# A change to a kernel

A Trainium2 kernel in raw Bass. Each change is traced through the code before it is run; then its result is given, and at the end why.

## The inputs

From the reference program:

~~~python
D_MODEL = 1024
BATCH = 1
SEQ = 256
DEPTH = 1
D_MIX = D_MODEL
MLSTM_WIDTH = D_MIX // 2
MLSTM_HEADS = 4
MLSTM_HEAD_DIM = MLSTM_WIDTH // MLSTM_HEADS
MLSTM_CHUNK = 64
CONV_WIDTH = 4
POOL_WIDTH = D_MIX - MLSTM_WIDTH
POOL_WINDOWS = (2, 4, 8, 16)
POOL_GROUPS = len(POOL_WINDOWS)
POOL_GROUP_DIM = POOL_WIDTH // POOL_GROUPS
N_IN = 4 * MLSTM_WIDTH + 2 * MLSTM_HEADS + POOL_WIDTH
N_EXPERTS = 32
TOP_K = 4
D_FF = D_MODEL
SWIGLU_LIMIT = 7.0
SWIGLU_ALPHA = 1.702
EXPERT_BLOCK = 128
EPS = 1e-5
FOX_HEADS = 8
FOX_HEAD_DIM = 128
FOX_WIDTH = FOX_HEADS * FOX_HEAD_DIM
FOX_BLOCK = 128
GDN_HEADS = 8
GDN_HEAD_K = 128
GDN_HEAD_V = 128
GDN_K_WIDTH = GDN_HEADS * GDN_HEAD_K
GDN_V_WIDTH = GDN_HEADS * GDN_HEAD_V
GDN_CONV = 4
GDN_CONV_CH = 2 * GDN_K_WIDTH + GDN_V_WIDTH
GDN_CHUNK = 64
D_FF_2 = 2816
FFN_CONV = 3
EPS_2 = 1e-6
D_IN = sum(IN_SIZES)
_drawn_inputs = setup_inputs
def setup_inputs(seed=0):
    out = dict(first_inputs(seed))
    for name, value in second_inputs(seed + 1).items():
        if name != "x":
            out[name + "_2"] = value
    return out
def setup_inputs(seed=0):
    import zlib
    import numpy as np
    out = dict(_drawn_inputs(seed))
    spreads = {}
    factors = {'ig_b': 64.0, 'b_gate': 8.0, 'b_up': 8.0, 'b_down': 8.0, 'gdn_norm_2': 3.723}
    for name, (base, spread) in spreads.items():
        noise = np.random.default_rng([zlib.crc32(name.encode()), seed]).standard_normal(out[name].shape)
        drawn = base * np.exp(spread * noise) if base else spread * noise
        out[name] = __import__('jax').numpy.asarray(drawn.astype(out[name].dtype))
    for name, factor in factors.items():
        out[name] = (out[name] * factor).astype(out[name].dtype)
    return out
~~~

## The kernel

This version passes the check below. Parts that the changes do not touch are left out, as marked.

~~~python
from contextlib import ExitStack
import numpy as np
import concourse.bass as bass
from concourse import mybir
F32 = mybir.dt.float32
F32R = mybir.dt.float32r
I32 = mybir.dt.int32
U32 = mybir.dt.uint32
ALU = mybir.AluOpType
ACT = mybir.ActivationFunctionType
AX = mybir.AxisListType
P = 128
D = 1024
S = 256
NT = S // P
KC = D // P
SLOTS = 6
PIECE = 4096
# ... lines 19 to 24 left out
class Ring:
    def __init__(self, sem, tag, buf, first=0, slots=SLOTS):
        self.buf, self.slots = buf, slots
        self.loaded = [sem(f"{tag}_loaded{s}") for s in range(slots)]
        self.first = first
# ... lines 30 to 35 left out
    def load(self, eng, g, dst, src):
        eng.dma_start(dst, src).then_inc(self.loaded[g % self.slots], 16)
    def landed(self, pe, g):
        pe.wait_ge(self.loaded[g % self.slots], 16 * (self.nth(g) + 1))
class Banks:
# ... lines 41 to 48 left out
        for key in keys:
# ... lines 50 to 53 left out
    def claim(self, pe, key):
        b, n = self.at[key]
        if n > 0:
            pe.wait_ge(self.free[b], n)
        return self.ps[:, b, :]
    def filled(self, last, key):
        last.then_inc(self.full[self.at[key][0]], 1)
    def take(self, eng, key):
        b, n = self.at[key]
        eng.wait_ge(self.full[b], n + 1)
        return self.ps[:, b, :]
    def release(self, last, key):
        last.then_inc(self.free[self.at[key][0]], 1)
    def moved(self, eng, key):
        b, n = self.at[key]
        eng.wait_ge(self.free[b], n + 1)
    def done(self, eng, key):
        self.take(eng, key)
class Units:
    BUFS = 4
# ... lines 74 to 80 stand in the diff
        for q, key in enumerate(keys):
            self.units.append((g, kind, q, key))
    def raw(self, u):
        g, kind, q, _ = self.units[u]
        p = self.ring.slot(g)
        if kind == "columns":
            return p.rearrange("p (c n) -> p c n", c=KC)[:, :, q * P:(q + 1) * P]
        if kind == "up":
# ... lines 89 to 92 left out
    def unnamed(self, u):
        return sum(self.units[w][3] is None for w in range(u + 1))
    def used(self, eng, u):
        key = self.units[u][3]
        if key is None:
            eng.wait_ge(self.sem("unit_used"), self.used_before + self.unnamed(u))
        else:
            self.banks.done(eng, key)
    def finish(self, last, u):
        key = self.units[u][3]
        if key is None:
            last.then_inc(self.sem("unit_used"), 1)
        else:
            self.banks.filled(last, key)
    def ahead(self, eng, who, n):
        for u in range(self.emitted.get(who, 0), min(n + self.BUFS, len(self.units))):
            self.emitted[who] = u + 1
            g, _, q, _ = self.units[u]
            hi = self.buf(self.high, u).rearrange("p (c n) -> p c n", c=KC)
            lo = self.buf(self.low, u).rearrange("p (c n) -> p c n", c=KC)
            if who == "high":
                if u >= self.BUFS:
                    self.used(eng, u - self.BUFS)
                eng.wait_ge(self.ring.loaded[g % self.ring.slots], landed_c(g))
                eng.copy(hi, self.raw(u)).then_inc(self.sem("high_split"), 1)
            elif who == ("low0", "low1")[u % 2]:
                eng.wait_ge(self.sem("high_split"), self.before["high"] + u + 1)
                eng.tensor_tensor(lo, self.raw(u), hi.bitcast(F32), ALU.subtract).then_inc(self.sem(who + "_split"), 1)
    def high_ready(self, pe, u):
        pe.wait_ge(self.sem("high_split"), self.before["high"] + u + 1)
    def ready(self, pe, u):
        pe.wait_ge(self.sem("low%d_split" % (u % 2)), self.before["low%d" % (u % 2)] + u // 2 + 1)
    def freed(self, sp, g):
        for who in (0, 1):
            n = sum(w[0] <= g for w in self.units[who::2])
            sp.wait_ge(self.sem("low%d_split" % who), self.before["low%d" % who] + n)
# ... lines 129 to 134 stand in the diff
        self.at = {"high": {}, "low0": {}, "low1": {}}
        self.emitted = {}
    def plan(self, g, kind, keys):
        for q, key in enumerate(keys):
            self.units.append((g, kind, q, key))
    def raw(self, u):
        g, kind, q, _ = self.units[u]
        p = self.ring.slot(g)
        if kind == "columns":
            return p.rearrange("p (c n) -> p c n", c=KC)[:, :, q * P:(q + 1) * P]
        return p[:, q * D:(q + 1) * D].rearrange("p (c n) -> p c n", c=2)
    def part(self, which, u):
        return which[:, u % self.BUFS, :].rearrange("p (c n) -> p c n", c=KC if self.units[u][1] == "columns" else 2)
    def hi(self, u):
        return self.part(self.high, u)
    def lo(self, u):
# ... lines 151 to 153 left out
    def unnamed(self, u):
        return sum(self.units[w][3] is None for w in range(u + 1))
    def made(self, who, what, ins):
        self.at[who][what] = len(self.at[who]) + 1
        ins.then_inc(self.sem(who + "_split"), 1)
    def wait(self, eng, who, what):
        eng.wait_ge(self.sem(who + "_split"), self.at[who][what])
    def ahead(self, eng, who, n):
        for u in range(self.emitted.get(who, 0), min(n, len(self.units))):
            self.emitted[who] = u + 1
            if who == "high":
                if u >= self.BUFS:
                    key = self.units[u - self.BUFS][3]
                    if key is None:
                        eng.wait_ge(self.sem("unit_used"), self.unnamed(u - self.BUFS))
# ... lines 169 to 172 left out
            elif who == self.maker(u):
                self.wait(eng, "high", u)
                self.made(who, u, eng.tensor_tensor(self.lo(u), self.raw(u), self.hi(u).bitcast(F32), ALU.subtract))
    def high_ready(self, pe, u):
        self.wait(pe, "high", u)
    def ready(self, pe, u):
        self.wait(pe, self.maker(u), u)
    def finish(self, last, u):
        key = self.units[u][3]
        if key is None:
            last.then_inc(self.sem("unit_used"), 1)
        else:
            self.banks.filled(last, key)
class Chain:
    def __init__(self, eng, sem, n=0):
        self.eng, self.sem, self.n = eng, sem, n
    def __call__(self, ins):
        self.n += 1
        ins.then_inc(self.sem, 1)
        self.wait()
    def mark(self, ins):
        self.n += 1
        ins.then_inc(self.sem, 1)
    def wait(self):
        self.eng.wait_ge(self.sem, self.n)
# ... lines 198 to 200 left out
def bcast(ap, n):
    return ap.unsqueeze(2).to_broadcast([ap.shape[0], ap.shape[1], n])
def build(nc, A, out):
    top = ExitStack()
    sems = {}
    def sem(name):
        if name not in sems:
            sems[name] = top.enter_context(nc.semaphore(name))
        return sems[name]
    def sb(name, shape, dt=F32, stack=None):
        return (stack or top).enter_context(nc.sbuf_tensor(name, shape, dt))
    with top:
        ps = top.enter_context(nc.psum_tensor("ps", [P, 8, 512], F32))
        ring01 = sb("ring01", [P, 2, PIECE])
# ... lines 215 to 220 stand in the diff
        tri = sb("tri", [P, P])
        ones = sb("ones", [P, 2 * P])
        sel = sb("sel", [8, 8, P], F32R)
# ... lines 224 to 226 left out
        prm1 = sb("prm1", [P, P])
        prm2 = sb("prm2", [P, P])
# ... lines 229 to 233 left out
        with ExitStack() as first:
            sb("spare_first", [P, PIECE], stack=first)
            hTh_first = sb("hTh_first", [P, KC, S], F32R, first)
        spare = sb("spare", [P, 2, PIECE], stack=ab)
# ... lines 238 to 252 left out
        ring = Ring(sem, "ringA", (ring01, ring25), first=5)
        pieces = Pieces(sem, ring, extra, spare, last_spare)
        banks = Banks(sem, "bankA", ps)
        k = Kit(nc, sem, ident, ones, stat, x, xn, hT)
        splits = Splits(sem, ring, banks, high_first, low_first)
        with ExitStack() as a:
            phase_a(nc, A, sem, lambda n, s, dt=F32: sb(n, s, dt, a), ring, banks, k, locals())
        ringC = Ring(sem, "ringC", (ring01,), slots=2)
        banksC = Banks(sem, "bankC", ps)
        with ExitStack() as b:
            phase_b(nc, A, sem, lambda n, s, dt=F32: sb(n, s, dt, b), ring, banks, locals())
        ab.close()
        high = sb("high", [P, Units.BUFS, D], F32R)
        low = sb("low", [P, Units.BUFS, D], F32R)
        hTh = sb("hTh", [P, KC, S], F32R)
        hTl = sb("hTl", [P, KC, S], F32R)
        units = Units(sem, ringC, banksC, high, low, splits)
# ... lines 270 to 281 left out
P1 = dict(norm1_g=0, norm2_g=8, head_norm_g=16, pool_scale=20, conv_w=24)
P2 = dict(norm_mix_2=0, norm_ffn_2=8, gdn_norm_2=16, gdn_conv_w_2=17)
class Kit:
    def __init__(self, nc, sem, ident, ones, stat, x, xn, hT):
        self.nc, self.sem, self.ident, self.ones, self.stat = nc, sem, ident, ones, stat
        self.x, self.xn, self.hT = x, xn, hT
# ... lines 288 to 301 left out
    def squares_of(self, act, t, h, n, junk):
        c = slice(h * D // 2, (h + 1) * D // 2)
        i = 4 * n + 2 * h + t
        act.activation(junk[:, t, c], self.x[:, t, c], ACT.Square, accum_out=self.stat[:, i:i + 1])\
            .then_inc(self.sem("norm_squares"), 1)
# ... lines 307 to 310 left out
    def squares(self, act, tag, n, junk, before=None):
# ... lines 312 to 320 left out
    def scale(self, v, chain, tag, n, eps, order=None):
# ... lines 322 to 330 left out
    def row_root(self, act, tag, n, t):
# ... lines 332 to 335 left out
        act.activation(c, r, ACT.Sqrt, bias=c, scale=1.0 / D).then_inc(self.sem("norm_root"), 1)
# ... lines 337 to 346 left out
    def row_scale(self, v, chain, tag, n, t, order=None):
# ... lines 348 to 378 left out
    def evacuate(self, v, banks, tag, g, pairs=range(KC // 2)):
# ... lines 380 to 391 left out
class Pieces:
# ... lines 393 to 397 left out
    LATE = (47, 71, 95)
    def __init__(self, sem, ring, extra, spare, last_spare):
        self.loaded = ring.loaded + [sem("extra_loaded%d" % s) for s in range(2)]
        self.spare_loaded = sem("spare_loaded")
        self.before = [ring.nth(EXPERT + s) for s in range(SLOTS)] + [0, 0]
        self.places = [ring.slot(EXPERT + s) for s in range(SLOTS)] + [extra[:, s, :] for s in range(2)]
        self.spare = [spare[:, 0, :], spare[:, 1, :], last_spare[:, :]]
    def is_spare(self, n, first):
        return first and n in self.LATE
# ... lines 407 to 416 left out
    def load(self, sp, A, n, e, first=False):
        m, h = n % self.PER // 2, n % 2
        sp.dma_start(self.place(n, first), A[("w_gate", "w_up", "w_down")[m]][0][bass.ds(e, 1), h * 512:(h + 1) * 512, :]
                     .rearrange("a (p c) n -> p (a c n)", p=P)).then_inc(self.arrival(n, first), 16)
    def landed(self, pe, n, rnd):
        first = rnd is None
        s, per_round = self.at(n, first), self.ROUND * self.PER // self.SLOTS
        if self.is_spare(n, first):
            pe.wait_ge(self.spare_loaded, 16 * self.SPARE)
        elif first:
            pe.wait_ge(self.loaded[s], 16 * (self.before[s] + 1 + self.nth(n, first) // self.SLOTS))
        else:
            pe.wait_ge(self.loaded[s], 16 * (self.before[s] + 1 + self.nth(n, first) // self.SLOTS) + 16 * per_round * rnd)
        return self.place(n, first).rearrange("p (c n) -> p c n", c=4)
# ... lines 431 to 437 left out
        bank = banks.take(v, (tag, c // 2))
        v.wait_ge(k.sem(tag + "_high"), c // 2 * 2 + 2)
        last = v.scalar_tensor_tensor(low[:, c, :], bank[:, c % 2 * S:(c % 2 + 1) * S], g[:, c:c + 1],
                                      high[:, c, :].bitcast(F32), ALU.mult, ALU.subtract)
# ... lines 442 to 445 left out
def high_parts(k, act, banks, tag, g, high):
    for c in range(KC):
        bank = banks.take(act, (tag, c // 2))
        act.activation(high[:, c, :], bank[:, c % 2 * S:(c % 2 + 1) * S], ACT.Copy, scale=g[:, c:c + 1])\
# ... lines 450 to 455 left out
def phase_a(nc, A, sem, sb, ring, banks, k, env):
    x, xn, hT, ident, tri, ustrict, ones, sel = (env[n] for n in "x xn hT ident tri ustrict ones sel".split())
    prow1, prow2, prm1, prm2, slot, iota_cap, passes, f8, e4, iota_e, fold = (
        env[n] for n in "prow1 prow2 prm1 prm2 slot iota_cap passes f8 e4 iota_e fold".split())
# ... lines 460 to 465 stand in the diff
        return (extra if of is None else of)[:, slot, at:at + n].rearrange("p (%s) -> p %s" % (" ".join(names), " ".join(names)),
                                                   **dict(zip(names, shape)))
    part_sums = sb("part_sums", [P, S])
    qkT = part(0, 0, 8, S)
    rows = part(1, 0, 10, S)[0:4]
# ... lines 471 to 483 stand in the diff
    den = sb("den", [P, NT, NH])
    bst = sb("bst", [P, NT * NH, 6])
    mv = sb("mv", [P, NT * NH, 2])
# ... lines 487 to 497 left out
    cnt = sb("cnt", [1, NE])
    cm = sb("cm", [1, 4])
    w_in, w_out = A["w_in"][0], A["w_out"][0]
# ... lines 501 to 506 stand in the diff
        else:
            n = 2 * (g == K_)
            splits.plan(g, "columns", (None, (name, n), None, (name, n + 1)))
    banks.plan("prm1", *[("n1", j) for j in range(4)], "gr", "gates", *[("qk", j) for j in range(4)],
# ... lines 511 to 517 stand in the diff
    with nc.Block() as block:
        @block.sync
        def _(sp):
            sp.dma_start(x[:, :, :], A["x"][0].rearrange("(t p) d -> p t d", p=P)).then_inc(sem("x_in"), 16)
            for name, n in (("norm1_g", 8), ("norm2_g", 8), ("head_norm_g", 4), ("pool_scale", 4)):
                sp.dma_start(prow1[P1[name]:P1[name] + n, :],
# ... lines 524 to 531 left out
            for j, c0 in enumerate(IN_COLS):
                ring.load(sp, Q_ + j, piece(Q_ + j), w_in[:, c0:c0 + 512].rearrange("(c p) n -> p c n", p=P))
            for n in range(2):
                if n == 1:
                    banks.done(sp, ("qk", 1))
                ring.load(sp, OUT0 + n, piece(OUT0 + n),
                          w_out[:, n * 512:(n + 1) * 512].rearrange("(c p) n -> p c n", p=P))
                if n == 0:
# ... lines 540 to 543 left out
                    sp.dma_start(prow2[17:113, :], A["gdn_conv_w_2"][0].rearrange("i (c p) -> (i c) p", p=P))\
                        .then_inc(sem("prow2_in"), 16)
                    sp.dma_start(wr[:, :, :].rearrange("p (k c) n -> p k c n", k=2),
                                 A["w_router"][0].rearrange("(k p c) n -> p k c n", k=2, c=4)).then_inc(sem("wr_in"), 16)
# ... lines 548 to 556 stand in the diff
                pieces.load(sp, A, n, n // 6, True)
        @block.scalar
        def _(act):
# ... lines 560 to 562 left out
            k.squares(act, "n1", 0, hT[:, :, :].rearrange("p (t c) n -> p t (c n)", t=NT))
            k.root(act, "n1", 0)
            for j in range(4):
                if j == 3:
                    splits.ahead(act, "high", 1)
                banks.moved(act, ("n1", j))
                splits.made("high", ("hT", j), act.copy(hTh[:, 2 * j:2 * j + 2, :], hT[:, 2 * j:2 * j + 2, :]))
            bank = banks.take(act, "gr")
            banks.release(act.copy(part_sums[:, :], bank[:, 0:S]), "gr")
# ... lines 572 to 578 left out
            splits.ahead(act, "high", 7)
            act.wait_ge(sem("nm"), 1)
            act.activation(rows[:, EM, :], rows[:, NM, :], ACT.Exp).then_inc(sem("em"), 1)
            for j, ahead in enumerate((9, 10, 12, 14)):
                banks.moved(act, ("qk", j))
                act.activation(qkT[:, 2 * j:2 * j + 2, :], qkT[:, 2 * j:2 * j + 2, :], ACT.Silu)\
                    .then_inc(sem("qk_silu"), 1)
                splits.ahead(act, "high", ahead)
# ... lines 587 to 590 left out
            for j in range(2):
                splits.ahead(act, "high", 16 + j)
                bank = banks.take(act, ("u", j))
# ... lines 594 to 617 stand in the diff
                bank = banks.take(act, ("n2", j))
                for c in (2 * j, 2 * j + 1):
                    last = act.activation(hT[:, c, :], bank[:, (c % 2) * S:(c % 2 + 1) * S], ACT.Copy,
                                          scale=env["g2"][:, c:c + 1])
                banks.release(last, ("n2", j))
            banks.done(act, "gates")
            bank = banks.take(act, "lg")
            banks.release(act.copy(part_sums[:, :], bank[:, 0:S]), "lg")
# ... lines 626 to 630 left out
        def _(g):
# ... lines 632 to 663 left out
            src = uT
            for n in range(4):
                dst = (pa, pb)[n % 2]
                w = 1 << n
                chain.mark(g.tensor_tensor(dst[:, n:, w:], src[:, n:, w:], src[:, n:, :S - w], ALU.add))
                chain(g.tensor_copy(dst[:, n:, 0:w], src[:, n:, 0:w]))
# ... lines 670 to 675 stand in the diff
            def conv(j):
                bank = banks.take(v, ("qk", j))
                for i in range(4):
                    for c in (2 * j, 2 * j + 1):
                        o = (c % 2) * S
                        w = prm1[:, 24 + 8 * (3 - i) + c:25 + 8 * (3 - i) + c]
# ... lines 682 to 686 left out
                        if i < 3:
                            chain.mark(last)
                    if i < 3:
                        chain.wait()
# ... lines 691 to 700 left out
            for j in range(4):
                splits.wait(v, "high", ("hT", j))
                splits.made("low0", ("hT", j), v.tensor_tensor(hTl[:, 2 * j:2 * j + 2, :], hT[:, 2 * j:2 * j + 2, :],
                                                              hTh[:, 2 * j:2 * j + 2, :].bitcast(F32), ALU.subtract))
# ... lines 705 to 746 left out
            splits.ahead(v, "low0", 14)
# ... lines 748 to 755 left out
            splits.ahead(v, "low0", 15)
            v.wait_ge(sem("decay_masked"), NT)
            for h in range(NH):
                bank = banks.take(v, ("sc", h))
                v.tensor_tensor(DT[:, 0, h, :], bank[:, 0:S], DT[:, 0, h, :], ALU.mult)
# ... lines 761 to 766 stand in the diff
                    pair = bank[:, 0:2 * (P + 1)].rearrange("p (h d) -> p h d", h=2)
                    dd = den[:, j, 2 * hp:2 * hp + 2]
                    em = ccol[:, 8 + 4 * j + 2 * hp:8 + 4 * j + 2 * hp + 2].unsqueeze(2)
# ... lines 770 to 777 left out
                    for h in range(2):
                        n = j * NH + 2 * hp + h
                        chain.mark(v.bn_stats(bst[:, n, :], hm[:, j, 2 * hp + h, :]))
            chain.wait()
            for n in range(NT * NH):
# ... lines 783 to 788 stand in the diff
                v1 = hm[:, n // NH, n % NH, :]
                chain.mark(v.tensor_scalar(v1, v1, mv[:, n, 0:1], rs[:, n:n + 1], ALU.subtract, ALU.mult))
            chain.wait()
            for t in range(NT):
                banks.moved(v, ("o", t))
# ... lines 794 to 803 stand in the diff
            for t in range(NT):
                for n in range(2):
                    bank = banks.take(v, ("out", n, t))
# ... lines 807 to 813 left out
            k.evacuate(v, banks, "n2", env["g2"], (0, 2))
# ... lines 815 to 822 left out
            chain.wait()
            for t in range(NT):
                chain.mark(v.max_index(i8[:, t, :], v8[:, t, :], lg[:, t, :]))
            chain.wait()
            chain(v.tensor_copy(f8[:, :, :], i8[:, :, :]))
            v.tensor_scalar(f8[:, :, 7:8], v8[:, :, 0:1], -1.0, None, ALU.mult).then_inc(sem("v8neg"), 1)
            for q in range(TOPK):
# ... lines 830 to 839 left out
                if q < TOPK - 1:
                    chain.wait()
            v.wait_ge(sem("e4"), NT)
            chain(v.reciprocal(es[:, :], es[:, :]))
            v.tensor_tensor(e4[:, :, :], e4[:, :, :], bcast(es[:, :], TOPK), ALU.mult).then_inc(sem("top_gates"), 1)
# ... lines 845 to 864 left out
        def _(pe):
# ... lines 866 to 891 left out
            def feature_major(u, key, between=None):
                bank = banks.claim(pe, key)
                for i in range(2):
                    out = bank[:, i * S:(i + 1) * S]
                    hi, lo = splits.hi(u + i), splits.lo(u + i)
                    splits.high_ready(pe, u + i)
                    for c in range(KC):
                        if u == i == 0 and c % 2 == 0:
                            splits.wait(pe, "high", ("hT", c // 2))
                        pe.matmul(out, hi[:, c, :], hTh[:, c, :], start=c == 0, stop=False)
                    for c in range(KC):
                        if u == i == 0 and c % 2 == 0:
                            splits.wait(pe, "low0", ("hT", c // 2))
# ... lines 905 to 911 left out
            def token_major(u, name):
                pair = [banks.claim(pe, (name, t)) for t in range(NT)]
                for q in range(4):
                    hi, lo = splits.hi(u + q), splits.lo(u + q)
# ... lines 916 to 975 left out
            for g in range(4):
                if g % 2 == 0:
                    bank = banks.claim(pe, ("pool", g // 2))
                last = pe.matmul(bank[:, (g % 2) * S:(g % 2 + 1) * S], pool_w[:, g, :], inv[:, g, :],
                                 start=True, stop=True)
# ... lines 981 to 997 stand in the diff
                for i in range(2):
                    for t in range(NT):
                        c = 2 * j + i
# ... lines 1001 to 1017 stand in the diff
            k.row_transposes(pe, banks, "n2", 1)
            pe.wait_ge(sem("wr_in"), 32)
            few_columns("lg", wr, "n2")
# ... lines 1021 to 1042 left out
            gather_rows(pe, banks.ps[:, ROWS_BANK, :], env["pick"], xn).then_inc(banks.full[ROWS_BANK], 1)
# ... lines 1044 to 1050 left out
def phase_b(nc, A, sem, sb, ring, banks, env):
    x, xn, ident, ones, prm1, slot, gate, iota_cap, passes, btab, f8, e4, iota_e, fold = (
        env[n] for n in "x xn ident ones prm1 slot gate iota_cap passes btab f8 e4 iota_e fold".split())
# ... lines 1054 to 1071 left out
    first = list(banks.uses)
    def bank_claim(pe, use, i):
        b, nth = use
        pe.wait_ge(banks.free[b], first[b] + uses[b] * i + nth)
        return banks.ps[:, b, :]
    def bank_take(eng, use, i):
        b, nth = use
        eng.wait_ge(banks.full[b], first[b] + uses[b] * i + nth + 1)
        return banks.ps[:, b, :]
    def bank_moved(eng, use, i):
        b, nth = use
        eng.wait_ge(banks.free[b], first[b] + uses[b] * i + nth + 1)
    def bank_done(eng, use, n):
        b, nth = use
        eng.wait_ge(banks.full[b], first[b] + uses[b] * (n - 1) + nth + 1)
    def bank_full(last, use):
        last.then_inc(banks.full[use[0]], 1)
    def bank_free(last, use):
        last.then_inc(banks.free[use[0]], 1)
    def total(t, h):
        return banks.ps[:, SUM + 2 * t + h, :]
    def passes_of(eng):
        eng.wait_ge(sem("passes"), 2)
        return eng.value_load(passes[0:1, 0:1], min_val=1, max_val=S // CAP)
    with nc.Block() as block:
# ... lines 1097 to 1128 left out
        def _(v):
# ... lines 1130 to 1142 left out
            def weights(q):
# ... lines 1144 to 1146 left out
                chain.wait()
# ... lines 1148 to 1155 left out
            def picks(e, p):
                for t in range(NT):
                    v.tensor_scalar(pick[:, t, :], iota_cap[:, 0, :], slot[:, t, bass.ds(e, 1)],
                                    pass0[:, bass.ds(p, 1)], ALU.subtract, ALU.is_equal).then_inc(sem("picks"), 1)
# ... lines 1160 to 1191 left out
            for t in range(NT):
                for h in range(2):
# ... lines 1194 to 1198 left out
                    v.tensor_tensor(x[:, t, c], total(t, h), env["gain"][:, c], ALU.mult).then_inc(sem("gained"), 1)
                v.wait_ge(sem("gained"), 2)
                chain.mark(v.bn_stats(half_stats[:, t, :], x[:, 0, t * 512:(t + 1) * 512]))
            chain.wait()
# ... lines 1203 to 1211 left out
            chain.wait()
# ... lines 1213 to 1215 left out
        def _(act):
# ... lines 1217 to 1223 left out
            with act.Fori(0, steps) as i:
                bank_moved(act, GATE, i)
                act.activation(sg[:, :], gt[:, :], ACT.Sigmoid, scale=1.702).then_inc(sem("sig"), 1)
# ... lines 1227 to 1243 left out
            act.wait_ge(sem("norm_mean"), env["k"].nth("nm"))
            act.activation(stat[:, 14:16], stat[:, 14:16], ACT.Sqrt).then_inc(sem("norm_root"), 1)
        @block.tensor
        def _(pe):
# ... lines 1248 to 1258 left out
            def scatter_before(i, final=False):
                pe.wait_ge(banks.free[G_T], first[G_T] + uses[G_T] * i)
                pe.wait_ge(banks.free[DN], first[DN] + i)
# ... lines 1262 to 1350 left out
def plan_units(units):
    g = 0
    def piece(kind, keys):
        nonlocal g
        units.plan(g, kind, keys)
        g += 1
# ... lines 1357 to 1372 left out
def columns(pe, units, banks, u, keys, xh, xl, before=None, as_they_come=False):
    for q in range(4):
# ... lines 1375 to 1377 left out
        wh = units.buf(units.high, u + q)
        wl = units.buf(units.low, u + q)
# ... lines 1380 to 1396 left out
def rows(pe, units, banks, u, keys, xh, xl, before=None):
    bank = [banks.claim(pe, key) for key in keys]
    for q in range(4):
        if before:
            before(q)
        wh = units.buf(units.high, u + q).rearrange("p (c n) -> p c n", c=2)
        wl = units.buf(units.low, u + q).rearrange("p (c n) -> p c n", c=2)
# ... lines 1404 to 1419 left out
def rows_in_turn(pe, units, banks, u, keys, xh, xl):
    for t in range(NT):
        bank = banks.claim(pe, keys[t])
        a = slice(t * P, (t + 1) * P)
        for kc in range(KC):
# ... lines 1425 to 1427 left out
            wh = units.buf(units.high, u + q)[:, c * 512:(c + 1) * 512]
            wl = units.buf(units.low, u + q)[:, c * 512:(c + 1) * 512]
# ... lines 1430 to 1445 left out
def phase_c(nc, A, sem, sb, ring, banks, k, env):
    x, xn, hT, ident, tri, ones, sel, prm2, units, hTh, hTl, yf, yg, prm1, prow1, prow2, stat = (
        env[n] for n in "x xn hT ident tri ones sel prm2 units hTh hTl yf yg prm1 prow1 prow2 stat".split())
# ... lines 1449 to 1508 left out
    flat = hT[:, :, :].rearrange("p (t c) n -> p t (c n)", t=NT)
    with nc.Block() as block:
# ... lines 1511 to 1527 left out
        def _(act):
# ... lines 1529 to 1535 left out
            act.copy(wg2_high, wg2).then_inc(sem("wg2_high"), 1)
# ... lines 1537 to 1540 left out
            def gate_rows():
# ... lines 1542 to 1557 left out
                act.copy(row_high[:, GC:BETA + 1, :], rowp[:, :, :]).then_inc(sem("row_high"), 1)
                act.copy(row_high[:, NEGC, :], temp[:, TB, :]).then_inc(sem("row_high"), 1)
# ... lines 1560 to 1565 left out
            for hg in range(2):
                u0 = UNITS_GROUP * hg
                for w in range(3):
                    if hg and w == 1:
                        delta_high(0)
                    for j in range(2):
# ... lines 1572 to 1577 left out
                        part = gT[:, w, 2 * j:2 * j + 2, :]
                        act.activation(part, part, ACT.Silu).then_inc(sem("g_silu"), 1)
# ... lines 1580 to 1670 left out
        def _(g):
# ... lines 1672 to 1677 left out
            for l in range(LEVELS):
                if l == 1:
                    g.wait_ge(sem("low0_split"), units.before["low0"] + 1)
# ... lines 1681 to 1695 left out
            chain.wait()
# ... lines 1697 to 1720 left out
        def _(v):
            chain = Chain(v, sem("dveC"))
            c1, r1, r2 = (stat[:, i:i + 2] for i in (8, 10, 14))
            for t in range(NT):
                v.tensor_scalar(xn[:, t, :], x[:, t, :], r2[:, t:t + 1], None, ALU.mult).then_inc(sem("norm_scaled"), 1)
# ... lines 1726 to 1730 left out
            v.tensor_tensor(wg2_low, wg2, wg2_high.bitcast(F32), ALU.subtract).then_inc(sem("wg2_low"), 1)
# ... lines 1732 to 1759 left out
            def conv(w, name, hg, halves=(0, 1)):
                for j in halves:
                    units.ahead(v, "low0", UNITS_GROUP * hg + 4 * w + 2 * j + 2)
                    bank = banks.take(v, (name, hg, j))
                    for i in range(4):
# ... lines 1765 to 1775 left out
                        if i < 3:
                            chain.wait()
# ... lines 1778 to 1786 left out
            for hg in range(2):
# ... lines 1788 to 1793 left out
                if hg == 0:
                    v.wait_ge(sem("row_high"), 2)
                    v.tensor_tensor(row_low[:, GC:BETA + 1, :], rowp[:, :, :], row_high[:, GC:BETA + 1, :].bitcast(F32),
                                    ALU.subtract).then_inc(sem("row_low"), 1)
                    v.tensor_tensor(row_low[:, NEGC, :], temp[:, TB, :], row_high[:, NEGC, :].bitcast(F32),
                                    ALU.subtract).then_inc(sem("row_low"), 1)
# ... lines 1800 to 1813 left out
                for j in range(4):
                    v.wait_ge(sem("ss_root"), 4 * hg + j + 1)
                    part = gT[:, j // 2, 2 * (j % 2):2 * (j % 2) + 2, :].rearrange("p h s -> p (h s)")
# ... lines 1817 to 1888 left out
                chain.wait()
# ... lines 1890 to 1897 left out
        def _(pe):
# ... lines 1899 to 1905 left out
            def gate_columns():
                pe.wait_ge(sem("wg2_low"), 1)
                bank = banks.claim(pe, "rt")
                for c in range(KC):
                    wh, wl = wg2_high[:, c, :], wg2_low[:, c, :]
# ... lines 1911 to 2080 left out
def phase_e(nc, A, sem, sb, ring, banks, k, env):
    x, hT, ident, ones, prm2, prow1, prow2, units, hTh, hTl, yf, yg = (
        env[n] for n in "x hT ident ones prm2 prow1 prow2 units hTh hTl yf yg".split())
# ... lines 2084 to 2086 left out
    part = sb("part", [P, 2, 512])
# ... lines 2088 to 2092 left out
    def flat(ap, n, j):
        return ap[:, 4 * n + 2 * j:4 * n + 2 * j + 2, :].rearrange("p h s -> p (h s)")
    with nc.Block() as block:
# ... lines 2096 to 2104 left out
        def _(act):
            for n in range(2):
# ... lines 2107 to 2119 left out
                for j in range(2):
                    units.ahead(act, "high", u0 + 12 + 2 * j + 2)
                    act.wait_ge(sem("mixed"), 2 * n + j + 1)
                    act.copy(flat(mix_high, n, j), part[:, j, :]).then_inc(sem("mix_high"), 1)
# ... lines 2124 to 2138 left out
        def _(v):
            def ahead(n):
                units.ahead(v, "low0", n)
            for n in range(2):
# ... lines 2143 to 2150 left out
                for j in range(2):
# ... lines 2152 to 2157 left out
                    v.tensor_tensor(part[:, j, :], part[:, j, :], sgg[:, j, :], ALU.add).then_inc(sem("mixed"), 1)
                for j in range(2):
                    v.wait_ge(sem("mix_high"), 2 * n + j + 1)
                    v.tensor_tensor(flat(mix_low, n, j), part[:, j, :], flat(mix_high, n, j).bitcast(F32),
                                    ALU.subtract).then_inc(sem("mix_low"), 1)
# ... lines 2163 to 2200 left out
def phase_d(nc, A, out, sem, sb, ring, banks, k, env):
    x, xn, hT, ident, prm2, prow1, prow2, units, hTh, hTl = (
        env[n] for n in "x xn hT ident prm2 prow1 prow2 units hTh hTl".split())
# ... lines 2204 to 2210 left out
    UD = U0 + 4 * NUP
# ... lines 2212 to 2214 left out
    with nc.Block() as block:
# ... lines 2216 to 2233 left out
        def _(act):
            flat = hT[:, :, :].rearrange("p (t c) n -> p t (c n)", t=NT)
# ... lines 2236 to 2309 left out
        def _(pe):
# ... lines 2311 to 2313 left out
            def down(c, t, n):
                a = slice(t * P, (t + 1) * P)
                wh = units.buf(units.high, UD + c)[:, n * 512:(n + 1) * 512]
                wl = units.buf(units.low, UD + c)[:, n * 512:(n + 1) * 512]
# ... lines 2318 to 2356 left out
~~~

## The check

Each version is built for the chip and then run in the instruction-level simulator with its race detector on. The run must end, and the outputs must be finite and agree with the reference within bounds. A version can fail by a data race, a semaphore race, a deadlock, NaN or inf, wrong values, a read of memory that it has not written, or a refusal by the build. The simulator fills memory that was never written with NaN and refuses most reads of bytes that still belong to an earlier tile.

## Change 1, to the kernel above

~~~diff
--- before.py
+++ after.py
@@ -74,7 +74,7 @@
     def __init__(self, sem, ring, banks, high, low, splits):
         self.sem, self.ring, self.banks, self.high, self.low = sem, ring, banks, high, low
         self.before = {who: len(splits.at[who]) for who in splits.at}
-        self.used_before = splits.unnamed(len(splits.units) - 1)
+        self.used_before = splits.unnamed(len(splits.units) - 1) + splits.OUT_PAIRS
         self.units = []
         self.emitted = {}
     def plan(self, g, kind, keys):
@@ -129,6 +129,8 @@
 class Splits:
     BUFS = 3
     BY_ONE = (4, 6, 8, 10, 12)
+    OUT_PAIRS = 2
+    OUT_LOW0 = ((0, 3), (1, 2), (1, 1))
     def __init__(self, sem, ring, banks, high, low):
         self.sem, self.ring, self.banks, self.high, self.low = sem, ring, banks, high, low
         self.units = []
@@ -215,6 +217,7 @@
         x = sb("x", [P, NT, D])
         with ExitStack() as first:
             hTl_first = sb("hTl_first", [P, KC, S], F32R, first)
+            yTl_first = sb("yTl_first", [P, KC, S], F32R, first)
         xn = sb("xn", [P, NT, D])
         hT = sb("hT", [P, KC, S])
         ident = sb("ident", [P, P])
@@ -460,6 +463,7 @@
     pieces, extra, spare = env["pieces"], env["extra"], env["spare"]
     W = NH * P
     hTh, hTl = env["hTh_first"], env["hTl_first"]
+    yTh, yTl = hTh, env["yTl_first"]
     def part(slot, at, *shape, of=None):
         n = int(np.prod(shape))
         names = "abc"[:len(shape)]
@@ -471,13 +475,12 @@
     pool_w = part(1, 10 * S, 4, P, of=spare)
     wg = part(1, 12 * S, KC, 32, of=spare)
     tcount = part(1, 13 * S, S, of=spare)
-    yT = part(0, 0, KC, S, of=spare)
     vext = part(0, KC * S, NT, NH, P + 1, of=spare)
     og = part(1, 12 * S, NT, W)
     pa = part(1, 0, 4, S)
     pb = part(1, 4 * S, 4, S)
     inv = part(1, 8 * S, 4, S)
-    uT = yT[:, 0:4, :]
+    uT = part(0, 0, 4, S, of=spare)
     DT = part(0, 8 * S, NT, NH, S)
     hm = qkT[:, 0:4, :].rearrange("p (t a) (b d) -> p t (a b) d", t=NT, b=2)
     sel_plain = part(1, 12 * S, 8, P)[0:8]
@@ -501,6 +504,29 @@
     IN_COLS = [0, W, 2 * W, 4 * W + 2 * NH, 3 * W]
     Q_, K_, V_, U_, O_, OUT0, OUT1 = range(5, 12)
     splits = env["splits"]
+    def out_pair(n, q):
+        two = lambda tile: tile.rearrange("p (c n) -> p c n", c=2)
+        flat = lambda tile: two(tile.rearrange("p c n -> p (c n)"))
+        if (n, q) == (0, 2):
+            return flat(hTl[:, 0:4, :]), flat(hTl[:, 4:8, :])
+        if (n, q) == (1, 1):
+            return flat(yTh[:, 4:8, :]), flat(yTl[:, 4:8, :])
+        b = {(0, 3): 2, (1, 2): 0, (1, 3): 1, (0, 0): 2, (0, 1): 0, (1, 0): 1}[n, q]
+        return two(splits.high[:, b, :]), two(splits.low[:, b, :])
+    def out_raw(n, q):
+        return piece(OUT0 + n)[:, 2 * q:2 * q + 2, :]
+    def out_pair_used(eng, i):
+        eng.wait_ge(sem("unit_used"), splits.unnamed(len(splits.units) - 1) + i + 1)
+    def out_high(act, n, q):
+        ring.landed(act, OUT0 + n)
+        splits.made("high", ("out", n, q), act.copy(out_pair(n, q)[0], out_raw(n, q)))
+    def out_low(eng, n, q):
+        who = "low0" if (n, q) in Splits.OUT_LOW0 else "low1"
+        hi, lo = out_pair(n, q)
+        splits.wait(eng, "high", ("out", n, q))
+        splits.made(who, ("out", n, q), eng.tensor_tensor(lo, out_raw(n, q), hi.bitcast(F32), ALU.subtract))
+    LOW0_UNITS = 4 + 20 - len(Splits.BY_ONE)
+    LOW1_UNITS = len(Splits.BY_ONE)
     for g, name in ((Q_, "qk"), (K_, "qk"), (V_, "v"), (U_, "u"), (O_, "o")):
         if name in ("v", "o"):
             splits.plan(g, "rows", (None, None, None, (name, 1)))
@@ -511,7 +537,7 @@
                "cols", ("mb", 0), ("mb", 1), ("v", 0), ("v", 1), *[("sc", h) for h in range(NH)],
                ("u", 0), ("u", 1), ("o", 0), ("o", 1), *[("num", j, hp) for j in range(NT) for hp in range(2)],
                ("pool", 0), ("pool", 1),
-               ("out", 0, 0), ("out", 0, 1), ("out", 1, 0), ("ym", 0), ("ym", 1), ("out", 1, 1), "prm2",
+               ("out", 0, 0), ("out", 0, 1), ("out", 1, 0), ("out", 1, 1), ("ym", 0), ("ym", 1), "prm2",
                *[("n2", j) for j in range(4)], "lg", "lgt", "rk")
     def piece(g):
         return ring.slot(g).rearrange("p (c n) -> p c n", c=KC)
@@ -548,9 +574,14 @@
                     sp.dma_start(brt[:, :], A["b_router"].to_broadcast([P, NE])).then_inc(sem("wr_in"), 16)
             sp.dma_start(env["g2"][:, :].rearrange("p (k c) -> p k c", k=2),
                          A["norm2_g"][0].rearrange("(k p c) -> p k c", k=2, c=4)).then_inc(sem("g2_in"), 16)
-            for n, use in ((0, ("qk", 3)), (1, ("v", 1)), (2, ("u", 1)), (3, ("o", 1)), (Pieces.LATE[2], ("o", 1)), (Pieces.LATE[1], ("pool", 1)),
-                           (6, ("ym", 1)), (7, ("ym", 1)), (4, ("out", 0, 1)), (5, ("out", 1, 1)), (Pieces.LATE[0], ("out", 1, 1))):
-                banks.done(sp, use)
+            for n, use in ((0, ("qk", 3)), (1, ("v", 1)), (2, ("u", 1)), (3, ("o", 1)), (Pieces.LATE[0], ("pool", 1)),
+                           (6, ("ym", 1)), (7, ("ym", 1)), (4, None), (5, None), (Pieces.LATE[1], ("out", 1, 1)),
+                           (Pieces.LATE[2], ("out", 1, 1))):
+                if use is not None:
+                    banks.done(sp, use)
+                else:
+                    sp.wait_ge(sem("low0_split"), LOW0_UNITS + (1 if n == 4 else 3))
+                    sp.wait_ge(sem("low1_split"), LOW1_UNITS + (4 if n == 4 else 5))
                 if n == Pieces.LATE[2]:
                     for m, name in enumerate(("b_gate", "b_up", "b_down")):
                         sp.dma_start(env["btab"][32 * m:32 * m + 32, :], A[name][0]).then_inc(sem("btab_in"), 16)
@@ -594,24 +625,39 @@
                 last = act.copy(uT[:, 2 * j:2 * j + 2, :], bank.rearrange("p (c t) -> p c t", c=2))
                 banks.release(last, ("u", j))
             splits.ahead(act, "high", 20)
+            act.wait_ge(sem("unit_used"), splits.unnamed(17))
+            out_high(act, 0, 3)
+            act.wait_ge(sem("unit_used"), splits.unnamed(18))
+            out_high(act, 1, 2)
             for t in range(NT):
                 bank = banks.take(act, ("o", t))
                 last = act.activation(og[:, t, :], bank, ACT.Sigmoid)
                 banks.release(last, ("o", t))
-            for g in range(4):
-                if g % 2 == 0:
-                    bank = banks.take(act, ("pool", g // 2))
-                last = act.activation(yT[:, 4 + g, :], bank[:, (g % 2) * S:(g % 2 + 1) * S], ACT.Copy,
-                                      scale=prm1[:, P1["pool_scale"] + g:P1["pool_scale"] + g + 1])
-                if g % 2:
-                    banks.release(last, ("pool", g // 2))
+            def y_high(j, key, scale):
+                bank = banks.take(act, key)
+                for i in range(2):
+                    last = act.activation(yTh[:, 2 * j + i, :], bank[:, i * S:(i + 1) * S], ACT.Copy,
+                                          scale=prm1[:, scale + i:scale + i + 1])
+                splits.made("high", ("y", j), last)
+            out_high(act, 0, 2)
+            out_high(act, 1, 3)
+            for j in range(2):
+                y_high(2 + j, ("pool", j), P1["pool_scale"] + 2 * j)
             k.prepare(act)
             act.wait_ge(sem("hvar"), 1)
             act.activation(rs[:, :], rs[:, :], ACT.Sqrt).then_inc(sem("hroot"), 1)
+            out_pair_used(act, 0)
+            out_high(act, 0, 0)
+            out_pair_used(act, 1)
+            out_high(act, 0, 1)
+            for j in range(2):
+                y_high(j, ("ym", j), P1["head_norm_g"] + 2 * j)
+            out_high(act, 1, 0)
+            out_high(act, 1, 1)
             for t in range(NT):
                 for n in range(2):
                     banks.moved(act, ("out", n, t))
-                    k.squares_of(act, t, n, 1, hT[:, :, :].rearrange("p (t c) n -> p t (c n)", t=NT))
+                    k.squares_of(act, t, n, 1, xn)
                 k.row_root(act, "n2", 1, t)
             act.wait_ge(sem("g2_in"), 16)
             for j in (1, 3):
@@ -670,6 +716,8 @@
                 src = dst
                 chain(g.tensor_tensor(inv[:, n, :], inv[:, n, :], dst[:, n, :], ALU.mult))
             g.tensor_tensor(inv[:, :, :], inv[:, :, :], uT[:, :, :], ALU.subtract).then_inc(sem("pooled"), 1)
+            for n, q in ((0, 2), (1, 3), (0, 0), (0, 1), (1, 0)):
+                out_low(g, n, q)
         @block.vector
         def _(v):
             chain = Chain(v, sem("dveA"))
@@ -761,6 +809,19 @@
                 last = v.tensor_tensor(DT[:, 1, h, P:], bank[:, S:S + P], DT[:, 1, h, P:], ALU.mult)
                 banks.release(last, ("sc", h))
             splits.ahead(v, "low0", 20)
+            out_low(v, 0, 3)
+            out_low(v, 1, 2)
+            def y_low(j, key, scale):
+                bank = banks.take(v, key)
+                splits.wait(v, "high", ("y", j))
+                for i in range(2):
+                    c = 2 * j + i
+                    last = v.scalar_tensor_tensor(yTl[:, c, :], bank[:, i * S:(i + 1) * S], prm1[:, scale + i:scale + i + 1],
+                                                  yTh[:, c, :].bitcast(F32), ALU.mult, ALU.subtract)
+                    if i == 0:
+                        chain.mark(last)
+                    else:
+                        banks.release(last, key)
             for j in range(NT):
                 for hp in range(2):
                     bank = banks.take(v, ("num", j, hp))
@@ -783,6 +844,8 @@
                 chain.mark(v.bn_aggr(mv[:, n, :], bst[:, n, :]))
             chain.wait()
             v.tensor_scalar(rs[:, :].unsqueeze(2), mv[:, :, 1:2], EPS1, None, ALU.add).then_inc(sem("hvar"), 1)
+            for j in range(2):
+                y_low(2 + j, ("pool", j), P1["pool_scale"] + 2 * j)
             v.wait_ge(sem("hroot"), 1)
             chain(v.reciprocal(rs[:, :], rs[:, :]))
             for n in range(NT * NH):
@@ -794,10 +857,8 @@
                 v.tensor_tensor(og[:, t, :], og[:, t, :], hm[:, t, :, :].rearrange("p h d -> p (h d)"), ALU.mult)\
                     .then_inc(sem("ym"), 1)
             for j in range(2):
-                bank = banks.take(v, ("ym", j))
-                last = v.tensor_tensor(yT[:, 2 * j:2 * j + 2, :], bank.rearrange("p (c t) -> p c t", c=2),
-                                       bcast(prm1[:, 16 + 2 * j:18 + 2 * j], S), ALU.mult)
-                banks.release(last, ("ym", j))
+                y_low(j, ("ym", j), P1["head_norm_g"] + 2 * j)
+            out_low(v, 1, 1)
             bank = banks.take(v, "prm2")
             last = v.tensor_copy(prm2[:, 0:113], bank[:, 0:113])
             banks.release(last, "prm2")
@@ -981,17 +1042,30 @@
                 if g % 2:
                     banks.filled(last, ("pool", g // 2))
             outs = {}
-            def pooled_half(n, t):
-                ring.landed(pe, OUT0 + n)
-                outs[n, t] = banks.claim(pe, ("out", n, t))
-                for c in range(4, KC):
-                    if n == t == 0 and c % 2 == 0:
-                        banks.moved(pe, ("pool", c // 2 - 2))
-                    pe.matmul(outs[n, t], yT[:, c, t * P:(t + 1) * P], piece(OUT0 + n)[:, c, :],
-                              start=c == 4, stop=False)
-            pooled_half(0, 0)
-            pooled_half(0, 1)
-            pooled_half(1, 0)
+            def out_low_made(n, q):
+                splits.wait(pe, "low0" if (n, q) in Splits.OUT_LOW0 else "low1", ("out", n, q))
+            def pooled_half(n, qs):
+                for t in range(NT):
+                    outs[n, t] = banks.claim(pe, ("out", n, t))
+                for kind in range(3):
+                    for q in qs:
+                        wh, wl = out_pair(n, q)
+                        if kind == 0:
+                            splits.wait(pe, "high", ("out", n, q))
+                            splits.wait(pe, "high", ("y", q))
+                        elif kind == 1:
+                            out_low_made(n, q)
+                        else:
+                            banks.moved(pe, ("pool", q - 2))
+                        for t in range(NT):
+                            a = slice(t * P, (t + 1) * P)
+                            for c in range(2):
+                                last = pe.matmul(outs[n, t], (yTl if kind == 2 else yTh)[:, 2 * q + c, a],
+                                                 (wl if kind == 1 else wh)[:, c, :],
+                                                 start=kind == c == 0 and q == qs[0], stop=False)
+                last.then_inc(sem("unit_used"), 1)
+            pooled_half(0, (3, 2))
+            pooled_half(1, (2, 3))
             pe.wait_ge(sem("ym"), NT)
             for j in range(2):
                 bank = banks.claim(pe, ("ym", j))
@@ -1001,17 +1075,27 @@
                         last = pe.transpose(bank[:, i * S + t * P:i * S + (t + 1) * P], og[:, t, c * P:(c + 1) * P],
                                             ident[:, :])
                 banks.filled(last, ("ym", j))
-            pooled_half(1, 1)
             pe.wait_ge(sem("prow2_in"), 16 * 4)
             bank = banks.claim(pe, "prm2")
             banks.filled(pe.transpose(bank[:, 0:113], prow2[0:113, :], ident[0:113, 0:113]), "prm2")
-            for j in range(2):
-                banks.moved(pe, ("ym", j))
             for t in range(NT):
+                a = slice(t * P, (t + 1) * P)
                 for n in range(2):
-                    for c in range(4):
-                        last = pe.matmul(outs[n, t], yT[:, c, t * P:(t + 1) * P], piece(OUT0 + n)[:, c, :],
-                                         start=False, stop=c == 3)
+                    for q in range(2):
+                        wh, wl = out_pair(n, q)
+                        for kind in range(3):
+                            if t == 0:
+                                if kind == 0:
+                                    splits.wait(pe, "high", ("out", n, q))
+                                    splits.wait(pe, "high", ("y", q))
+                                elif kind == 1:
+                                    out_low_made(n, q)
+                                else:
+                                    banks.moved(pe, ("ym", q))
+                            for c in range(2):
+                                last = pe.matmul(outs[n, t], (yTl if kind == 2 else yTh)[:, 2 * q + c, a],
+                                                 (wl if kind == 1 else wh)[:, c, :], start=False,
+                                                 stop=kind == 2 and q == c == 1)
                     banks.filled(last, ("out", n, t))
             k.row_transposes(pe, banks, "n2", 0)
             keep_busy(pe, banks.claim(pe, "lg"), ones, 3)
~~~

### Trace

1. The hunks in order:
 - `Units.used_before` gains `OUT_PAIRS` = 2, and `Splits` gains the constants `OUT_PAIRS` and `OUT_LOW0`.
 - `yTl_first` [P,8,256] F32R joins the `first` stack after `hTl_first`. `yTh` is `hTh`. `yT` goes, and `uT` becomes its own view at the same offset.
 - New helpers `out_pair`, `out_raw`, `out_high` and `out_low` split w_out into high and low parts, and SP gets two counts.
 - The bank plan puts ("out",1,1) before the two ym keys.
 - SP reorders pieces 4, 5 and the LATE ones, with counted waits for 4 and 5.
 - Act gets w_out highs and `y_high`, and the norm junk moves from `hT` to `xn`.
 - GpSimd gets five `out_low` calls.
 - Vector gets three `out_low` calls and `y_low`, which now releases the pool and ym banks.
 - PE does three products per pair, and each `pooled_half` increments unit_used once.

2. Aliasing of the new tensor. `hTl_first` takes 8·256·4 = 8192 bytes, and `yTl_first` the next 8192. The stack closes, then `xn` (2·1024·4 = 8192) and `hT` (8192) follow, so `hTl` lies on `xn`, `yTl` lies on `hT`, and the footprint does not grow. Is `hT` still read when Vector writes `yTl[:,4:8]`? Act's copies to `hTh` and Vector's low parts precede the projections. `y_low` takes ("pool",j), filled by PE after every projection matmul, and the Trainium skill states that matmuls complete in program order. The next writes to `hT` follow take of ("n2",j), transposed after the last out matmul. Nothing printed touches `hT` in between.

3. Does junk in `xn` hit `hTl`, which holds pair (0,2)? Junk is written after `banks.moved(act, ("out", n, t))`. PE reads the pair only in `pooled_half(0)`, earlier in its order. `row_scale` writes `xn[:,t]` after the root for t, itself after both squares for t. Junk for t=1 uses `xn[:,1]`, apart from `xn[:,0]`, which PE transposes. Ordered.

4. `hTh` sits at 16 KiB into spare, that is `spare[:,1,0:2048]`. `pool_w` starts at 10·256 = 2560, clear of it. Slot 0 holds `uT` (0..1023) and `vext` (2048..3079). LATE[0] goes to spare 0 after ("pool",1): PE had waited for pooled products of `uT`, and the num matmuls precede on PE. LATE[1] goes to spare 1 after ("out",1,1), the last reader of `yTh`. LATE[2] and btab wait for the same key. The placement of `high_first` is left out, but the later load only lengthens its life.

5. Unit buffers. The plans give None counts Q 2, K 2, V 3, U 2, O 3 = 12. Units 16..19 belong to O, so `unnamed(17)` = 11 and `unnamed(18)` = 12. Unit 17 is buffer 17%3 = 2 and (0,3) takes 2; unit 18 is buffer 0 and (1,2) takes 0; unit 19 is buffer 1 and (1,3) takes 1 after ("o",1). Second use: (0,0) in 2 waits for 13, (0,1) in 0 waits for 14, and (1,0) in 1 comes later still. `pooled_half(0)` read buffer 2 and `pooled_half(1)` read 0 and 1. (1,1) goes over `yTh[4:8]`/`yTl[4:8]`, whose last reads are in `pooled_half(1)`, closed by 14. `used_before` = 14 agrees.

6. (0,2) high is written to `hTl[0:4]` after both o banks are taken, hence after the last projection. GpSimd writes `hTl[4:8]` after that high part. Both are 1024 contiguous values viewed as [P,2,512], equal to `out_raw`.

7. SP counts. low0 has 4 hT parts plus 20−5 units = 19, then (0,3)=20, (1,2)=21, (1,1)=22. low1 has 5, then (0,2)=6, (1,3)=7, (0,0)=8, (0,1)=9, (1,0)=10. Piece 4 waits for 20 and 9: all of OUT0's four. Piece 5 waits for 22 and 10: all of OUT1's four. Each low part waited for its high part, so Act's raw reads are closed too. Could Vector get (1,1) to the count before (0,3)? It issues them in the listed order, and VectorE is strict FIFO.

8. Are the `at` entries present when looked up at trace time? Blocks stand in the order sync, scalar, gpsimd, vector, tensor. SP uses constants only; highs come from scalar, lows from gpsimd and vector before PE asks. `Units.before` reads the final lengths, including y entries (high: 4+20+8+4 = 36), matching the increments.

9. Banks, if assigned in turn over eight: num 0–3, pool 4–5, out(0,0) 6, (0,1) 7, (1,0) 0, (1,1) 1, ym 2–3, prm2 4, n2 5,6,7,0, lg 1. PE claims in this order. `keep_busy` on lg now needs ("out",1,1) free; Vector releases that after `filled` with no need for the later PE work. Lines of `Banks` are left out, but a permutation keeps the total uses. The old pool release by Act is replaced by Vector's. Do Act and Vector read one bank together? `y_low` waits for ("y",j), put on Act's second activation, so Act's reads are over.

10. Deadlock walk. PE `pooled_half(0)` needs out (0,3),(0,2), y 3,2 and `y_low` for both. Vector reaches `y_low` after hvar without hroot. Act does `y_high` first, then hvar, hroot, then waits for 13. GpSimd makes (0,2),(1,3) after pooled, then (0,0) after Act passes 13. `pooled_half(1)` needs (1,2) and (1,3), already made before Act's wait. PE then needs ym from Vector after hroot, fills ym, and Act's `y_high(0)`, Vector's `y_low(0)` follow. Vector's early `out_low(0,3)` waits for unit 17's use, whose low part it emitted with `ahead(..., 20)`. prm2's bank 4 is freed by `y_low(2)`. No cycle.

11. Arithmetic. Kinds give yh·wh + yh·wl + yl·wh. `start` is true only for kind 0, c 0, first q, once per bank; `stop` at kind 2, q 1, c 1. Chunks 2q+c match `out_raw`. Scales 20+2j+i and 16+2j+i match chunks 4+2j+i and 2j+i. Output width is 512 fp32, one bank. Operands are F32R on both sides, each written through an F32R view; GpSimd touches SBUF only.

12. Waits lost with the removed block: `ring.landed(pe, ...)` moves to Act, and lows and PE inherit it through high_split. Pieces 6 and 7 still follow ("ym",1), after the transposes of `og`.

13. The riskiest access is (1,1) written over `yTh[4:8]` and `yTl[4:8]`; it is closed by `out_pair_used(act, 1)` and the high wait. No fault is found; the residue lies in unprinted allocations. The forecast is a pass.

Verdict before the run: it passes the check (chance of passing: 84 in 100).

### Result

The version passed the check. It also gave the right result on a Trainium2 chip.

## Why change 1 passed

A near version deadlocked:

~~~text
DeadlockException: Deadlock detected!
simulate(): machine quiescent with 23 timeline(s) still parked — deadlock:
  core 0 I-1310: parked on SemWait { wait: SyncWait { sync_type: semaphore, id: 121, ant_name: Some("bankA_free4"), wait_mode: sem_ge_imm, wait_value: Some(4), wait_reg: None }, receive_overhead_ns: 29 }
  core 0 I-1459: parked on SemWait { wait: SyncWait { sync_type: semaphore, id: 96, ant_name: Some("barrier_Pool_Activation_PE_DVE_SP_gather"), wait_mode: sem_ge_imm, wait_value: Some(4), wait_reg: None }, receive_overhead_ns: 8 }
[cut]
~~~

From that version to this one:

~~~diff
--- before.py
+++ after.py
@@ -581,5 +581,5 @@
                     banks.done(sp, use)
                 else:
-                    sp.wait_ge(sem("low0_split"), LOW0_UNITS + (1 if n == 4 else 7))
+                    sp.wait_ge(sem("low0_split"), LOW0_UNITS + (1 if n == 4 else 3))
                     sp.wait_ge(sem("low1_split"), LOW1_UNITS + (4 if n == 4 else 5))
                 if n == Pieces.LATE[2]:
@@ -822,5 +822,5 @@
                         chain.mark(last)
                     else:
-                        splits.made("low0", ("y", j), last)
+                        banks.release(last, key)
             for j in range(NT):
                 for hp in range(2):
@@ -1057,5 +1057,5 @@
                             out_low_made(n, q)
                         else:
-                            splits.wait(pe, "low0", ("y", q))
+                            banks.moved(pe, ("pool", q - 2))
                         for t in range(NT):
                             a = slice(t * P, (t + 1) * P)
@@ -1092,5 +1092,5 @@
                                     out_low_made(n, q)
                                 else:
-                                    splits.wait(pe, "low0", ("y", q))
+                                    banks.moved(pe, ("ym", q))
                             for c in range(2):
                                 last = pe.matmul(outs[n, t], (yTl if kind == 2 else yTh)[:, 2 * q + c, a],
~~~

The change removes Act's and Vector's old releases of the pool and ym banks. The new reader `y_low` must therefore give them back, and it does so with `banks.release(last, key)` after its second chunk. In the near version that line was `splits.made("low0", ("y", j), last)`. It told PE that the low part existed, but freed no bank.

If the plan's 44 keys go round eight banks in turn (the assignment lines are left out), bank 4 holds ("n1",3), ("mb",0), ("u",0), ("pool",0) and then "prm2". `claim` of "prm2" waits for four frees, and only three come. This matches the parked wait on `bankA_free4` with value 4. I-1310 is likely that PE claim, since the message does not name the instruction. The second line, parked on the barrier, is a consequence.

Here one increment serves both purposes. It comes after Vector's two low chunks and after Act's high part, through `splits.wait(v, "high", ("y", j))`. So `banks.moved(pe, ("pool", q - 2))` and `banks.moved(pe, ("ym", q))` prove that `yTl` is written, and the bank is free as well. The four y marks leave `low0_split`, so SP's addend falls from 7 to 3, which is exactly the three pairs of `OUT_LOW0`. The deciding rule comes from the code: a bank's next claim needs every earlier use released.

The trace in hindsight. Steps 9 and 10 decided it: Vector's `y_low` replaces the old release, and "prm2's bank 4 is freed by y_low(2)", which is the bank in the near version's message. Step 7's counts recompute: 4+15 = 19, then 20, 21, 22 on low0, and 5 up to 10 on low1. Step 5's 11, 12, 13 and 14 also hold. The bank order in step 9 rests on left-out `Banks` lines, but the message's bank and value agree with it. Steps 3, 4 and 6 rest partly on unprinted bodies (`row_scale`, the placement of the spares, the end of `token_major`). The clean run raises no conflict there in the simulator, and the chip result was right as well.

To carry over. When a change moves the last read of a PSUM bank to another engine, check that the new reader increments the bank's free count, and follow the next claim of that bank. If marks move to or from a shared semaphore, recount every constant waited for on it.
